# A change to a kernel

A Trainium2 kernel in raw Bass. Each change is traced through the code before it is run; then its result is given, and at the end why.

## The inputs

From the reference program:

~~~python
D_MODEL = 1024
BATCH = 1
SEQ = 256
DEPTH = 2
HEAD_DIM = 64
N_HEADS_A = 8
N_HEADS_B = 8
MOBA_BLOCK = 256
MOBA_TOPK = 3
MOBA_QCHUNK = 32
DILATED_PAIRS = ((128, 1), (512, 4), (2048, 16))
BAND_BLOCK = 128
ROPE_THETA = 10000.0
GDN_QK_HEADS = 8
GDN_V_HEADS = 16
GDN_HEAD_DIM = 128
GDN_CONV = 4
GDN_CHUNK = 64
N_EXPERTS = 32
N_GROUPS = 4
EXPERTS_PER_GROUP = N_EXPERTS // N_GROUPS
TOP_K = 2
D_FF_EXPERT = 512
MOE_BLOCK = 256
LN_EPS = 1e-5
NORM_EPS = 1e-6
NEG = -1e30
N_EVEN = (DEPTH + 1) // 2
N_ODD = DEPTH // 2
AB_HEADS = N_HEADS_A + N_HEADS_B
AB_IN = 3 * AB_HEADS * HEAD_DIM
AB_OUT = AB_HEADS * HEAD_DIM
GDN_QK = GDN_QK_HEADS * GDN_HEAD_DIM
GDN_V = GDN_V_HEADS * GDN_HEAD_DIM
GDN_CONV_CH = 2 * GDN_QK + GDN_V
GDN_IN = GDN_CONV_CH + GDN_V + 2 * GDN_V_HEADS
DEEPNORM_ALPHA = (2.0 * DEPTH) ** 0.25
DEEPNORM_BETA = (8.0 * DEPTH) ** -0.25
kernel_name = "moba_dilated_gdn_grouped_moe_deepnorm"
f32 = jnp.float32
_drawn_inputs = setup_inputs
def setup_inputs(seed: int = 0) -> dict:
    key = jax.random.key(seed)
    ks = jax.random.split(key, 20)
    def nrm(k, shape, scale):
        return jax.random.normal(k, shape, f32) * scale
    beta = DEEPNORM_BETA
    dt = jnp.exp(jax.random.uniform(ks[6], (N_ODD, GDN_V_HEADS), f32, math.log(1e-3), math.log(1e-1)))
    return {
        "x": nrm(ks[0], (BATCH, SEQ, D_MODEL), 1.0),
        "ab_w_in": nrm(ks[1], (N_EVEN, D_MODEL, AB_IN), D_MODEL ** -0.5),
        "ab_w_out": nrm(ks[2], (N_EVEN, AB_OUT, D_MODEL), beta * AB_OUT ** -0.5),
        "gdn_w_in": nrm(ks[3], (N_ODD, D_MODEL, GDN_IN), D_MODEL ** -0.5),
        "gdn_conv_w": nrm(ks[4], (N_ODD, GDN_CONV, GDN_CONV_CH), GDN_CONV ** -0.5),
        "gdn_a_log": jnp.log(jax.random.uniform(ks[5], (N_ODD, GDN_V_HEADS), f32, 1.0, 16.0)),
        "gdn_dt_bias": dt + jnp.log(-jnp.expm1(-dt)),
        "gdn_norm_g": 1.0 + nrm(ks[7], (N_ODD, GDN_HEAD_DIM), 0.02),
        "gdn_w_out": nrm(ks[8], (N_ODD, GDN_V, D_MODEL), beta * GDN_V ** -0.5),
        "mix_ln_g": 1.0 + nrm(ks[9], (DEPTH, D_MODEL), 0.02),
        "mix_ln_b": nrm(ks[10], (DEPTH, D_MODEL), 0.02),
        "router_w": nrm(ks[11], (D_MODEL, N_EXPERTS), D_MODEL ** -0.5),
        "router_bias": nrm(ks[12], (N_EXPERTS,), 0.01),
        "moe_w1": nrm(ks[13], (DEPTH, N_EXPERTS, D_MODEL, D_FF_EXPERT), D_MODEL ** -0.5),
        "moe_w3": nrm(ks[14], (DEPTH, N_EXPERTS, D_MODEL, D_FF_EXPERT), D_MODEL ** -0.5),
        "moe_w2": nrm(ks[15], (DEPTH, N_EXPERTS, D_FF_EXPERT, D_MODEL), beta * D_FF_EXPERT ** -0.5),
        "ffn_ln_g": 1.0 + nrm(ks[16], (DEPTH, D_MODEL), 0.02),
        "ffn_ln_b": nrm(ks[17], (DEPTH, D_MODEL), 0.02),
    }
def setup_inputs(seed=0):
    import zlib
    import numpy as np
    out = dict(_drawn_inputs(seed))
    spreads = {}
    factors = {'gdn_norm_g': 8.0}
    for name, (base, spread) in spreads.items():
        noise = np.random.default_rng([zlib.crc32(name.encode()), seed]).standard_normal(out[name].shape)
        drawn = base * np.exp(spread * noise) if base else spread * noise
        out[name] = __import__('jax').numpy.asarray(drawn.astype(out[name].dtype))
    for name, factor in factors.items():
        out[name] = (out[name] * factor).astype(out[name].dtype)
    return out
~~~

## The kernel

This version passes the check below. Parts that the changes do not touch are left out, as marked.

~~~python
from contextlib import ExitStack
import numpy as np
import concourse.bass as bass
from concourse import mybir
F32 = mybir.dt.float32
BF16 = mybir.dt.bfloat16
I32 = mybir.dt.int32
U32 = mybir.dt.uint32
U8 = mybir.dt.uint8
ALU = mybir.AluOpType
ACT = mybir.ActivationFunctionType
AX = mybir.AxisListType.X
P = 128
D = 1024
SEQ = 256
NT = SEQ // P
DJ = D // P
HALF = 512
ALPHA = (2.0 * 2) ** 0.25
LN_EPS = 1e-5
NEG = -1e30
DH = 64
HEADS = 16
PAIRS = HEADS // 2
ATT_SCALE = DH ** -0.5
GH = 8
C = 64
NC_ = SEQ // C
GD = 128
GDN_SCALE = GD ** -0.5
NORM_EPS = 1e-6
TAPS = 4
QKV_CH = 4096
Z_BANKS = (0, 1, 4, 5)
ROW_BANKS = (2, 4)
LEVELS = 6
NE = 32
NG = 4
EG = NE // NG
FF = 512
CAP = 64
PASSES = SEQ // CAP
NIT = PASSES * NE
OWN_HEAD, OWN_STEP, OWN_LAST = 7, 7, 2
RING = 6
UNIT_ATT = 0
UNIT_MOE0 = UNIT_ATT + 8
UNIT_GDN = UNIT_MOE0 + 3 * NE
UNIT_MOE1 = UNIT_GDN + 16
UNITS = UNIT_MOE1 + 3 * NE
COLS = {}
# ... lines 52 to 56 left out
N_CONST = _at
# ... lines 58 to 60 left out
    def put(name, value):
        a, w = COLS[name]
        out[:, a:a + w] = value
# ... lines 64 to 86 left out
    def __init__(self, eng, sem):
        self.eng, self.sem, self.n, self.loop = eng, sem, 0, None
    def __call__(self, ins):
        ins.then_inc(self.sem, 1)
        self.n += 1
    def wait(self):
        self.eng.wait_ge(self.sem, self.n if self.loop is None else self.loop + self.n)
    def link(self, ins):
        self(ins)
        self.wait()
def build(nc, a, out):
    with ExitStack() as ctx:
        def sb(name, shape, dt=F32):
            return ctx.enter_context(nc.sbuf_tensor(name, shape, dt))
        def sem(name):
            return ctx.enter_context(nc.semaphore(name))
# ... lines 103 to 106 left out
        arena = sb("arena", [P, 72 * 256])
# ... lines 108 to 118 left out
        psum = [ctx.enter_context(nc.psum_tensor(f"bank{i}", [P, HALF], F32)) for i in range(8)]
        def k(name):
            at, w = COLS[name]
            return const[:, at:at + w]
        ident = k("ident")
        def area(kb, shape, dt=F32, size=4):
            n = int(np.prod(shape)) * size // 4
            at = int(kb * 256)
            v = arena[:, at:at + n]
            if dt != F32:
                v = v.bitcast(dt)
            if len(shape) == 1:
                return v
            names = "abcde"[:len(shape)]
            sizes = {n_: s for n_, s in zip(names[1:], shape[1:])}
            return v.rearrange(f"p ({' '.join(names)}) -> p {' '.join(names)}", **sizes)
# ... lines 135 to 160 left out
        def scratch(shape, dt=F32):
            nonlocal route_at
            n = int(np.prod(shape)) // (2 if dt == BF16 else 1)
            view = area(route_at / 256, shape, dt, 2 if dt == BF16 else 4)
            route_at += n
            return view
# ... lines 167 to 186 left out
        ty = area(48, [4, NC_, P])
# ... lines 188 to 203 left out
        gcol = sb("gcol", [P, 8, NC_ * GH])
# ... lines 205 to 216 left out
        own_act, own_dve = sem("own_act"), sem("own_dve")
# ... lines 218 to 230 left out
        cv_ps, xc_sb, cv_sb, ce_sb, si_sb, sq_sb, ss_ps, qk_sb, vt_ps, vt_sb = (
            sem(n) for n in ("cv_ps", "xc_sb", "cv_sb", "ce_sb", "si_sb", "sq_sb", "ss_ps", "qk_sb", "vt_ps", "vt_sb"))
        row_ps, dm_sb, dt_sb, kk_ps, att_sb = (sem(n) for n in ("row_ps", "dm_sb", "dt_sb", "kk_ps", "att_sb"))
        ly_ps, ly_sb, tl_ps, tri_sb, tt_ps, tt_sb = (
            sem(n) for n in ("ly_ps", "ly_sb", "tl_ps", "tri_sb", "tt_ps", "tt_sb"))
# ... lines 236 to 239 left out
        ss_sb, rms_sb = sem("ss_sb"), sem("rms_sb")
# ... lines 241 to 261 left out
        def moe_sems(name):
            return [sem(f"{name}_{s}") for s in ("pick", "gathered", "xe", "gpt", "w1_used", "h_ps", "sig", "hm", "hT_ps",
                                                 "hT", "y_ps", "y", "own", "scattered")]
# ... lines 265 to 269 left out
        def rows(w, cols):
            return w[:, cols].rearrange("(p j) n -> p j n", j=DJ)
        def tiles(w, cols):
            return w[:, cols].rearrange("(c p) n -> p c n", p=P)
        def expert_parts(layer, e):
            w1 = a["moe_w1"][layer, bass.ds(e, 1)].rearrange("a (p j) f -> (a p) j f", j=DJ)
            w3 = a["moe_w3"][layer, bass.ds(e, 1)].rearrange("a (p j) f -> (a p) j f", j=DJ)
            w2 = a["moe_w2"][layer, bass.ds(e, 1)].rearrange("a (h p c) n -> (a p) h (c n)", h=2, c=2)
            return w1, w3, w2
        def w2_view(slot):
            return ring[:, slot].rearrange("p (h q) n -> p h (q n)", h=2).rearrange("p h (c n) -> p h c n", c=2)
# ... lines 281 to 296 left out
            def load(u, src):
                if u >= RING:
                    sp.wait_ge(*consumed(u - RING))
                sp.dma_start(ring[:, u % RING], src).then_inc(slot_full[u % RING], 16)
            def part(m, slot):
                dst = ring[:, slot]
                return dst.rearrange("p (h q) n -> p h (q n)", h=2) if m == 2 else dst
# ... lines 304 to 358 left out
        def _(pool):
            def load_ln(n, g, b):
                pool.dma_start(lnp[:, 0], g.partition_broadcast(P)).then_inc(ln_in, 16)
                pool.dma_start(lnp[:, 1], b.partition_broadcast(P)).then_inc(ln_in, 16)
            def parts(layer):
                for t in range(NT):
                    pool.wait_ge(part_act, 4 * layer + t + 1)
                    nc.gpsimd.tensor_tensor(out=res[:, t].rearrange("p (j q) -> p j q", j=DJ),
                                            in0=x[:, t].rearrange("p (q j) -> p j q", j=DJ), in1=xs[:, t, 0],
                                            op=ALU.subtract).then_inc(left_sb, 1)
                for t in range(NT):
                    pool.wait_ge(part_act, 4 * layer + 2 + t + 1)
                    nc.gpsimd.tensor_tensor(out=xs[:, t, 2], in0=res[:, t].rearrange("p (j q) -> p j q", j=DJ),
                                            in1=xs[:, t, 1], op=ALU.subtract).then_inc(xs_sb, 1)
            nc.gpsimd.memset(zeros_b[:], 0.0).then_inc(init, 1)
            nc.gpsimd.memset(flag[:], 0).then_inc(init, 1)
            nc.gpsimd.memset(eps[:], NORM_EPS).then_inc(init, 1)
            load_ln(0, a["mix_ln_g"][0], a["mix_ln_b"][0])
            pool.dma_start(levels_in, a["levels"].rearrange("p (n q) -> p n q", n=LEVELS)).then_inc(small_in, 16)
            pool.dma_start(rw[:], a["router_w"].rearrange("(p j) e -> p j e", j=DJ)).then_inc(small_in, 16)
            pool.dma_start(rbias[:], a["router_bias"].partition_broadcast(P)).then_inc(small_in, 16)
# ... lines 380 to 397 left out
            for h in range(GH):
                if h == 4:
                    pool.wait_ge(tr2_ps, 16)
                nc.gpsimd.tensor_copy(triT[:, h % 4], ident.unsqueeze(1).to_broadcast([P, NC_, P])).then_inc(init, 1)
            pool.wait_ge(tl_ps, 2 * (LEVELS - 1) * 4)
            load_ln(2, a["mix_ln_g"][1], a["mix_ln_b"][1])
            pool.wait_ge(x_ready, 6)
# ... lines 405 to 407 left out
        def _(pe):
            mm, transpose = nc.tensor.matmul, nc.tensor.transpose
            zeros_row = zeros_b[:].unsqueeze(1).to_broadcast([P, 4, P])
            def slot_ready(u):
                pe.wait_ge(slot_full[u % RING], 16 * (u // RING + 1))
            def transpose_x(n):
                for t in range(NT):
                    if n:
                        pe.wait_ge(x_ready, 2 * (n - 1) + 1 + t)
                        pe.wait_ge(mix_ps, 4 * n)
                        pe.wait_ge(y_sb, 2 * n)
                    for b in range(4):
                        for jj in range(2):
                            j = 2 * b + jj
                            last = transpose(psum[b][:, jj * SEQ + t * P:jj * SEQ + (t + 1) * P], x[:, t, j::DJ], ident)
                        if t:
                            last.then_inc(xT_ps, 1)
# ... lines 425 to 445 left out
                def transpose_qk(n):
                    i = qk.index(n)
                    for t in range(NT):
                        pe.wait_ge(rope_sb, 2 * i + t + 1)
                        if i:
                            pe.wait_ge(qkT_sb, 2 * (i - 1) + t + 1)
                        for q in range(4):
                            last = transpose(psum[6 + t][:, q * P:(q + 1) * P], qk_tok[:, t, q * P:(q + 1) * P], ident)
                        last.then_inc(tr_ps, 1)
# ... lines 455 to 460 left out
                def scores(h):
                    e, pair, bank = h % 2, h // 2, psum[h % 2]
                    if h >= 2:
                        pe.wait_ge(s_read, h - 1)
                    part = slice(e * DH, (e + 1) * DH)
                    mm(bank[:, 0:P], qkT[part, 0, pair, 0:P], qkT[part, 1, pair, 0:P], start=True, stop=True)
                    mm(bank[:, P:3 * P], qkT[part, 0, pair, P:SEQ], qkT[part, 1, pair, :],
                       start=True, stop=True).then_inc(s_ps, 1)
                def transpose_p(h):
                    pe.wait_ge(p_sb, h + 1)
                    if h >= 2:
                        pe.wait_ge(pT_sb, h - 1)
                    for q in range(3):
                        last = transpose(psum[2 + h % 2][:, q * P:(q + 1) * P], s_sb[:, h % 4, q * P:(q + 1) * P], ident)
                    last.then_inc(pT_ps, 1)
                def values(h):
                    e, pair = h % 2, h // 2
                    pe.wait_ge(pT_sb, h + 1)
                    if pair >= 2:
                        pe.wait_ge(oT_sb, pair - 1)
                    o = psum[4 + pair % 2][e * DH:(e + 1) * DH]
                    col = slice(h * DH, (h + 1) * DH)
                    mm(o[:, 0:SEQ], vtk[:, 0, col], pT[:, h % 2, 0:SEQ], start=True, stop=False)
                    mm(o[:, P:SEQ], vtk[:, 1, col], pT[:, h % 2, SEQ:3 * P], start=False, stop=True).then_inc(o_ps, 1)
# ... lines 485 to 501 left out
            def router(layer):
# ... lines 503 to 521 left out
                mm(r[:, 2 * NE:3 * NE], ones_b[:], both_b[:, 1], start=False, stop=True).then_inc(rank_ps, 1)
            def gather(s, b, wait):
                pe.wait_ge(s.pick, wait + s.e)
                for j in range(DJ):
                    for t in range(NT):
                        for part in range(3):
                            mm(psum[4][:, j * CAP:(j + 1) * CAP], xs[:, t, part, j], pick[:, b, t],
                               start=(t == 0 and part == 0), stop=(t == NT - 1 and part == 2))
                for t in range(NT):
                    last = transpose(psum[5][:, t * P:(t + 1) * P],
                                     gpick[:, b, t].rearrange("p d s -> p (d s)"), ident)
                last.then_inc(s.gathered, 1)
            def scatter(s, b, wait):
                pe.wait_ge(s.y, wait + s.g)
                pe.wait_ge(s.gpt, wait + s.g)
                for t in range(NT):
                    for h in range(2):
                        part = slice(h * CAP, (h + 1) * CAP)
                        last = mm(psum[2 * h + t][:], gpT[part, b, t], y_e[part], start=False, stop=False,
                                  skip_group_check=True)
                return last
# ... lines 543 to 580 left out
            def moe(layer, u0):
                router(layer)
                pe.wait_ge(xs_sb, 2 * (layer + 1))
                pe.wait_ge(flag_sb, layer + 1)
                experts(fast[layer], slot_full, NE, u0)
                over = pe.value_load(flag[0:1, layer, 0:1])
                with pe.If(over > CAP):
                    experts(more[layer], more_full[layer], NIT - NE, 0)
                with pe.Else():
                    pe.nop()
                for b in (0, 2, 1, 3):
                    mm(psum[b][:], zeros_b[:], zeros_row, start=False, stop=True).then_inc(mix_ps, 1)
            def gdn():
# ... lines 594 to 609 left out
                def squares(m):
                    pe.wait_ge(sq_sb, m + 1)
                    if m >= 2:
                        pe.wait_ge(ss_sb, m // 2 * 2)
                    mm(psum[2 + 2 * (m % 2)][:], k("ones"), sq[:, m % 2].rearrange("p a b -> p (a b)"), start=True,
                       stop=True).then_inc(ss_ps, 1)
                def v_tokens(m):
                    h = m - 8
                    pe.wait_ge(si_sb, m + 1)
                    if h >= 2:
                        pe.wait_ge(vt_sb, h - 1)
                    for c in range(NC_):
                        last = transpose(psum[6 + m % 2][:, c * P:(c + 1) * P], vT[:, m % 2, c].rearrange("p e i -> p (e i)"), ident)
                    last.then_inc(vt_ps, 1)
                def decay_rows(half):
                    for n in range(4):
                        h = 4 * half + n
                        bank = psum[ROW_BANKS[half] + n][:].rearrange("p (c e i) -> p c e i", c=NC_, e=2)
                        for e in range(2):
                            last = mm(bank[:, :, e], ident[0:16, 2 * h + e:2 * h + e + 1].to_broadcast([16, P]),
                                      gcT[:], start=True, stop=True)
                        last.then_inc(row_ps, 1)
                for n in range(18):
                    if n < 16:
                        project(n)
                    if n == 0:
                        pe.wait_ge(gdn_in, 80)
                        transpose(psum[7][:, 0:P], cw_in, ident).then_inc(cw_ps, 1)
                        for j in range(DJ):
                            last = mm(psum[3][0:48, 0:SEQ], wba[:, j], xT[:, j], start=(j == 0), stop=(j == DJ - 1))
                        last.then_inc(ba_ps, 1)
                    if n == 12:
                        pe.wait_ge(ss_sb, 8)
                        pe.wait_ge(col_sb, 1)
                        decay_rows(0)
                    if 3 <= n < 11:
                        squares(n - 3)
                    if n >= 10:
                        v_tokens(n - 2)
                    if n == 4:
                        pe.wait_ge(gc_sb, 1)
                        for w in range(2):
                            src = gT[0:16, 2] if w else gcT[:]
                            for c in range(NC_):
                                for e in range(2):
                                    last = mm(psum[3][e * C:(e + 1) * C, (w * NC_ + c) * GH:(w * NC_ + c + 1) * GH],
                                              src[:, c * C:(c + 1) * C], ident[0:16, e:16:2], start=True, stop=True)
                        last.then_inc(col_ps, 1)
                pe.wait_ge(qk_sb, 8)
                pe.wait_ge(vt_sb, 8)
                pe.wait_ge(dt_sb, 8)
                for half in range(2):
# ... lines 662 to 677 left out
                    for lv in range(1, LEVELS):
# ... lines 679 to 684 left out
                        for n in range(4):
# ... lines 686 to 689 left out
                            for c in range(NC_):
                                left, right = (ty, triT) if lv == LEVELS - 1 else (triT, ty)
                                last = mm(psum[4 + n][:, c * P:(c + 1) * P], left[:, n, c], right[:, n, c], start=True,
                                          stop=True)
                            last.then_inc(tl_ps, 1)
                        if lv < LEVELS - 1:
                            for n in range(4):
# ... lines 697 to 701 left out
                    if half == 0:
                        pe.wait_ge(tri_sb, (LEVELS - 1) * 4)
                        decay_rows(1)
                    for n in range(4):
# ... lines 706 to 710 left out
                    pe.wait_ge(kt_sb, 4 * half + 4)
                    pe.wait_ge(tri_sb, (half + 1) * (LEVELS - 1) * 4)
                    def read_state(g):
                        c, n = g // 4, g % 4
                        h = 4 * half + n
                        G = half * 16 + g
# ... lines 717 to 728 left out
                    def solve(g):
                        c, n = g // 4, g % 4
                        G = half * 16 + g
                        if c:
                            pe.wait_ge(r_sb, G + 1)
                        if g >= 2:
                            pe.wait_ge(vd_sb, G - 1)
                            pe.wait_ge(vn_sb, G - 1)
                        rhs = rres[:, g % 2] if c else vtok[:, 0, 4 * half + n]
                        mm(psum[2 + g % 2][:, 0:P], triT[:, n, c], rhs, start=True, stop=True).then_inc(tr2_ps, 1)
                    def finish(g):
                        c, n = g // 4, g % 4
                        G = half * 16 + g
# ... lines 742 to 793 left out
            def gated_transpose(i):
                zz, cp = i // 2, i % 2
                pe.wait_ge(og_sb, i + 1)
                if i >= 2:
                    pe.wait_ge(gt_sb, i - 1)
                for hh in range(2):
                    for cc in range(2):
                        last = transpose(psum[2 + i % 2][:, (2 * hh + cc) * P:(2 * hh + cc + 1) * P],
                                         vtok[:, 2 * cp + cc, 2 * zz + hh], ident)
                last.then_inc(gt_ps, 1)
# ... lines 804 to 808 left out
        def _(act):
            do = nc.scalar.activation
            own = Own(act, own_act)
            def copy(o, i, **kw):
                return do(o, i, ACT.Copy, **kw)
            def inverse_root(n):
                for t in range(NT):
                    var, r = spread[:, t, 0:1], spread[:, t, 1:2]
                    act.wait_ge(var_sb, 2 * n + t + 1)
                    own.link(do(r, var, ACT.Ln))
                    do(r, r, ACT.Exp, scale=-0.5).then_inc(rstd_sb, 1)
            def evacuate_xT(n):
                for b in range(4):
                    act.wait_ge(xT_ps, 4 * n + b + 1)
                    copy(xT[:, 2 * b:2 * b + 2], psum[b][:].rearrange("p (j t) -> p j t", j=2)).then_inc(xT_sb, 1)
            def attention():
                evacuate_xT(0)
                def evacuate_qkT(i):
                    g, w = i // 2, i % 2
                    for t in range(NT):
                        act.wait_ge(tr_ps, 2 * i + t + 1)
                        copy(qkT[:, w, 4 * g:4 * g + 4, t * P:(t + 1) * P],
                             psum[6 + t][:].rearrange("p (q t) -> p q t", q=4)).then_inc(qkT_sb, 1)
# ... lines 832 to 866 left out
                def experts(s, steps):
                    with act.Fori(0, steps) as n:
                        act.wait_ge(s.gathered, n + (1 + s.e))
                        copy(xeT.rearrange("p j s -> p (j s)"), psum[4][:]).then_inc(s.xe, 1)
                        act.wait_ge(s.h_ps, n + (1 + s.e))
                        do(eh, psum[5][:, 0:SEQ], ACT.Tanh, scale=0.5).then_inc(s.sig, 1)
                        act.wait_ge(s.hT_ps, n + (1 + s.e))
                        copy(hT.rearrange("p c g s -> p (c g s)"), psum[6][:, 0:SEQ]).then_inc(s.hT, 1)
# ... lines 875 to 881 left out
            def gdn():
                evacuate_xT(2)
                def decays(half, n):
                    h = 4 * half + n
                    rowv = psum[ROW_BANKS[half] + n][:].rearrange("p (c e i) -> p c e i", c=NC_, e=2)
                    act.wait_ge(dm_sb, h + 1)
                    do(sdec[:, h], rowv[:, :, :, C - 1], ACT.Exp).then_inc(dt_sb, 1)
                    do(ty[:, n], ty[:, n], ACT.Exp).then_inc(dt_sb, 1)
                    if n == 3:
                        dec = gcol[:, 5].rearrange("p (c h) -> p c h", h=GH)[:, :, 4 * half:4 * half + 4]
                        do(dec, dec, ACT.Exp).then_inc(dec_exp, 1)
                for n in range(18):
# ... lines 894 to 917 left out
                        act.wait_ge(si_sb, m + 1)
                        if m >= 2:
                            act.wait_ge(ss_ps, m - 1)
                        do(sq[:, m % 2], gq[:, m // 4, 2 * (m % 4):2 * (m % 4) + 2], ACT.Square).then_inc(sq_sb, 1)
                    if 4 <= n < 12 and n % 2 == 0:
                        m = n - 4
                        if m:
                            act.wait_ge(qk_sb, m)
                        for i in range(2):
                            act.wait_ge(ss_ps, m + i + 1)
                            own(do(rn[:, i].rearrange("p a b -> p (a b)"), psum[2 + 2 * i][:], ACT.Ln, bias=eps[:],
                                   scale=0.25))
                        own.wait()
                        for i in range(2):
                            do(rn[:, i], rn[:, i], ACT.Exp, scale=-0.5).then_inc(ss_sb, 1)
                    if n == 5:
                        act.wait_ge(col_sb, 1)
                        do(gcol[:, 2], gcol[:, 0], ACT.Exp).then_inc(col_exp, 1)
                    if n == 14:
                        for h in range(4):
                            decays(0, h)
                    if n >= 10:
                        h = n - 10
                        act.wait_ge(vt_ps, h + 1)
                        copy(vtok[:, :, h], psum[6 + h % 2][:].rearrange("p (c d) -> p c d", c=NC_),
                             scale=0.5).then_inc(vt_sb, 1)
                for half in range(2):
                    for lv in range(LEVELS):
                        for n in range(4 if lv else 0):
                            act.wait_ge(ly_ps, (half * (LEVELS - 1) + lv - 1) * 4 + n + 1)
                            if lv == 1:
                                act.wait_ge(att_sb, 4 * half + n + 1)
                            copy(ty[:, n].rearrange("p c i -> p (c i)"), psum[n][:]).then_inc(ly_sb, 1)
                        for n in range(4 if lv < LEVELS - 1 else 0):
                            act.wait_ge(tt_ps, (half * (LEVELS - 1) + lv) * 4 + n + 1)
                            dst = triT if lv else tri
                            copy(dst[:, n].rearrange("p c i -> p (c i)"), psum[n][:]).then_inc(tt_sb, 1)
                    for n in range(4):
                        if half == 0:
# ... lines 957 to 959 left out
                    for g in range(17):
                        G = half * 16 + g
                        c, n = g // 4, g % 4
                        u = c * GH + 4 * half + n
                        if g >= 1:
# ... lines 965 to 969 left out
                            if g1 >= 2:
                                act.wait_ge(ao_ps, G1 - 1)
                                act.wait_ge(vd_sb, G1 - 1)
                            copy(vnew[:, g1 % 2], psum[2 + g1 % 2][:, 0:P], scale=gcol[:, 1, u:u + 1]).then_inc(vn_sb, 1)
                        if g < 16 and g >= 4:
                            u = g // 4 * GH + 4 * half + g % 4
                            act.wait_ge(r_sb, G + 1)
                            if g >= 6:
                                act.wait_ge(ao_sb, G - 1)
                            copy(oq[:, g % 2], psum[g % 2][:, 0:P], scale=gcol[:, 3, u:u + 1]).then_inc(oq_sb, 1)
                act.wait_ge(ao_sb, 32)
                for u in range(32):
                    c, h = u // GH, u % GH
                    if u:
                        own.wait()
                    own(do(zt[:, 0, 0:P], vtok[:, c, h], ACT.Square, accum_out=gcol[:, 7, u:u + 1]))
                own.wait()
                own.link(do(gcol[:, 7], gcol[:, 7], ACT.Ln, bias=eps[:], scale=1.0 / GD))
                do(gcol[:, 7], gcol[:, 7], ACT.Exp, scale=-0.5).then_inc(rms_sb, 1)
                for i in range(10):
                    if i < 8:
# ... lines 991 to 1016 left out
        def _(dve):
            v = nc.vector
            own = Own(dve, own_dve)
            def layer_norm(n):
                def summed(t, h):
                    return psum[2 * h + t][:] if n % 2 else y[:, t, h * HALF:(h + 1) * HALF]
                def gained(t):
                    for h in range(2):
                        col = slice(h * HALF, (h + 1) * HALF)
                        ins = v.scalar_tensor_tensor(out=y[:, t, col], in0=summed(t, h), scalar=mv[:, t, 0:1],
                                                     in1=lnp[:, 0, col], op0=ALU.subtract, op1=ALU.mult)
                        if n % 2 and h:
                            ins.then_inc(y_sb, 1)
                            dve.wait_ge(y_sb, 2 * n + t + 1)
                        else:
                            own(ins)
                def scaled(t):
                    var, r, w = (spread[:, t, i:i + 1] for i in range(3))
                    dve.wait_ge(rstd_sb, 2 * n + t + 1)
                    own.link(v.tensor_tensor(out=w, in0=r, in1=r, op=ALU.mult))
                    own.link(v.tensor_tensor(out=w, in0=w, in1=var, op=ALU.mult))
                    own.link(v.tensor_scalar(out=w, in0=w, scalar1=-0.5, scalar2=1.5, op0=ALU.mult, op1=ALU.add))
                    own.link(v.tensor_tensor(out=r, in0=r, in1=w, op=ALU.mult))
                    v.scalar_tensor_tensor(out=x[:, t], in0=y[:, t], scalar=r, in1=lnp[:, 1], op0=ALU.mult,
                                           op1=ALU.add).then_inc(x_ready, 1)
                dve.wait_ge(ln_in, 32 * (n + 1))
                for t in range(NT):
                    for h in range(2):
                        dve.wait_ge(mix_ps, 4 * n + (4 if n % 2 else 2 * t + h + 1))
                        col = slice(h * HALF, (h + 1) * HALF)
                        if n % 2 == 0:
# ... lines 1048 to 1054 left out
                        own(v.bn_stats(stats[:, t, h], summed(t, h)))
                    own.wait()
                    own.link(v.bn_aggr(mv[:, t], stats[:, t]))
                    v.tensor_scalar(out=spread[:, t, 0:1], in0=mv[:, t, 1:2], scalar1=LN_EPS, scalar2=None,
                                    op0=ALU.add).then_inc(var_sb, 1)
                    gained(t)
                    if t == 0 and n % 2 == 0:
                        own.wait()
                        scaled(0)
                own.wait()
                for t in range(NT if n % 2 else 1):
                    scaled(t if n % 2 else 1)
            def attention():
# ... lines 1068 to 1095 left out
                for n in range(HEADS + 1):
                    if n < HEADS:
# ... lines 1098 to 1101 left out
                        v.scalar_tensor_tensor(out=s_sb[:, b], in0=psum[n % 2][:, 0:384], scalar=-ATT_SCALE,
                                               in1=k("mask_a" if n < 8 else "mask_b"), op0=ALU.mult,
                                               op1=ALU.subtract).then_inc(s_read, 1)
                        dve.wait_ge(s_read, n + 1)
                        own(v.tensor_reduce(out=neg_max[:, b, 0:1], in_=s_sb[:, b, 0:P], axis=AX, op=ALU.min))
# ... lines 1107 to 1119 left out
            def route(layer):
                iota = k("iota")
                def over(view, n, at):
                    view = view.unsqueeze(at)
                    shape = list(view.shape)
                    shape[at] = n
                    return view.to_broadcast(shape)
# ... lines 1127 to 1131 left out
                for t in range(NT):
                    for g in range(NG):
                        own(v.max(out=top[:, t, g], in_=sel[:, t, g * EG:(g + 1) * EG]))
                own.wait()
                own.link(v.tensor_tensor(out=gsum[:, :, 0:NG], in0=top[:, :, :, 0], in1=top[:, :, :, 1], op=ALU.add))
                for t in range(NT):
                    own(v.max(out=m8[:, t], in_=gsum[:, t]))
                own.wait()
                for t in range(NT):
                    own(v.max_index(out=i8[:, t], in_max=m8[:, t], in_values=gsum[:, t]))
                own.wait()
                own.link(v.tensor_tensor(out=goh, in0=over(iota[:, 0:NG], NT, 1),
                                         in1=i8[:, :, 0:1].to_broadcast([P, NT, NG]), op=ALU.is_equal))
# ... lines 1145 to 1148 left out
                for t in range(NT):
                    own(v.max(out=m8[:, t], in_=ing[:, t]))
                own.wait()
                for t in range(NT):
                    own(v.max_index(out=i8[:, t], in_max=m8[:, t], in_values=ing[:, t]))
                own.wait()
                own.link(v.tensor_tensor(out=loh, in0=over(over(iota[:, 0:EG], 2, 1), NT, 1),
                                         in1=i8[:, :, 0:2].unsqueeze(3).to_broadcast([P, NT, 2, EG]), op=ALU.is_equal))
# ... lines 1157 to 1163 left out
                for t in range(NT):
                    own(v.tensor_scalar(out=gate[:, t, 0:NIT].rearrange("p (q e) -> p q e", e=NE),
                                        in0=over(t32[:, t], PASSES, 1), scalar1=gs[:, t:t + 1], scalar2=None,
                                        op0=ALU.mult))
                own.wait()
                dve.wait_ge(rank_ps, layer + 1)
                own(v.tensor_reduce(out=cnt, in_=psum[6][:, 2 * NE:3 * NE], axis=AX, op=ALU.max))
# ... lines 1171 to 1176 left out
                v.tensor_copy(flag[:, layer, 0:1], cnt).then_inc(flag_sb, 1)
                own.wait()
            def experts(s, steps, base):
                o2 = Own(dve, s.own)
                o2.n = s.o
                def picks(n, b):
                    for t in range(NT):
                        at = pos[:, t, bass.ds(n + base, 1)]
                        o2(v.tensor_scalar(out=pick[:, b, t], in0=k("iota"), scalar1=at, scalar2=None, op0=ALU.is_equal))
                        ins = v.tensor_scalar(out=gpick[:, b, t], in0=k("iota").unsqueeze(1).to_broadcast([P, 2, CAP]),
                                              scalar1=at, scalar2=gate[:, t, bass.ds(n + base, 1)],
                                              op0=ALU.is_equal, op1=ALU.mult)
                        o2(ins)
                    o2.wait()
                    dve.sem_inc(s.pick, 1)
                o2(v.memset(y_e, 0.0))
# ... lines 1193 to 1225 left out
            def moe(layer):
                route(layer)
                experts(fast[layer], NE, 0)
                dve.wait_ge(flag_sb, layer + 1)
                over = dve.value_load(flag[0:1, layer, 0:1])
                with dve.If(over > CAP):
                    dve.wait_ge(fast[layer].scattered, 1 + fast[layer].runs)
                    experts(more[layer], NIT - NE, NE)
                with dve.Else():
                    dve.nop()
                layer_norm(1 + 2 * layer)
            def gdn():
# ... lines 1238 to 1240 left out
                own.link(v.tensor_scalar(out=gT[hi, 0], in0=psum[3][hi, 0:SEQ], scalar1=ab[hi, 0:1], scalar2=None,
                                         op0=ALU.add))
                own.link(v.tensor_scalar(out=gT[hi, 1], in0=gT[hi, 0], scalar1=-1.0, scalar2=None, op0=ALU.mult))
                v.tensor_tensor(out=gT[hi, 1], in0=gT[hi, 0], in1=gT[hi, 1], op=ALU.min).then_inc(ba_ab, 1)
                dve.wait_ge(ba_exp, 2)
                own(v.tensor_scalar(out=ab[hi, 3:4], in0=ab[hi, 2:3], scalar1=-1.0, scalar2=None, op0=ALU.mult))
                own.link(v.tensor_scalar(out=gT[0:16, 2], in0=gT[0:16, 4], scalar1=1.0, scalar2=None, op0=ALU.add))
                own(v.reciprocal(gT[0:16, 2], gT[0:16, 2]))
                dve.wait_ge(ba_sp, 1)
                own.link(v.scalar_tensor_tensor(out=gT[hi, 0], in0=gT[hi, 0], scalar=0.0, in1=gT[hi, 1], op0=ALU.max,
                                                op1=ALU.add))
                own.link(v.tensor_scalar(out=gT[0:16, 3], in0=gT[hi, 0], scalar1=ab[hi, 3:4], scalar2=None, op0=ALU.mult))
                for c in range(NC_):
                    col = slice(c * C, (c + 1) * C)
                    own(v.tensor_tensor_scan(out=gcT[:, col], data0=k("ones")[0:16, 0:C], data1=gT[0:16, 3, col],
                                             initial=0.0, op0=ALU.mult, op1=ALU.add))
                own.wait()
                dve.sem_inc(gc_sb, 1)
                def decays(half):
                    for n in range(4):
                        h = 4 * half + n
                        dve.wait_ge(row_ps, h + 1)
                        if half:
                            dve.wait_ge(tl_ps, (LEVELS - 1) * 4)
                        bank = psum[ROW_BANKS[half] + n]
                        for c in range(NC_):
                            u = c * GH + h
                            own(v.scalar_tensor_tensor(out=ty[:, n, c], in0=bank[:, c * P:(c + 1) * P],
                                                       scalar=gcol[:, 0, u:u + 1], in1=k("decay_mask"),
                                                       op0=ALU.subtract, op1=ALU.add))
                        rowv = bank[:].rearrange("p (c e i) -> p c e i", c=NC_, e=2)
                        for e in range(2):
                            part = slice(e * C, (e + 1) * C)
                            own(v.tensor_tensor(out=gcol[part, 5].rearrange("p (c h) -> p c h", h=GH)[:, :, h],
                                                in0=rowv[part, :, e, C - 1],
                                                in1=gcol[part, 0].rearrange("p (c h) -> p c h", h=GH)[:, :, h],
                                                op=ALU.subtract))
                        own.wait()
                        dve.sem_inc(dm_sb, 1)
                dve.wait_ge(cw_sb, 1)
                for n in range(18):
                    if n < 16:
                        b = n % 2
                        dve.wait_ge(xc_sb, n + 1)
                        if n >= 2:
                            dve.wait_ge(si_sb, n - 1)
                        for tap in range(TAPS):
                            for i in range(2):
                                ch = 2 * n + i
                                wt = cw[:, tap * 32 + ch:tap * 32 + ch + 1]
                                src = xc[:, b, i, tap:tap + SEQ]
                                if tap == 0:
                                    own(v.tensor_scalar(out=cv[:, b, i], in0=src, scalar1=wt, scalar2=None, op0=ALU.mult))
                                else:
                                    own(v.scalar_tensor_tensor(out=cv[:, b, i], in0=src, scalar=wt, in1=cv[:, b, i],
                                                               op0=ALU.mult, op1=ALU.add))
                            own.wait()
                        dve.sem_inc(cv_sb, 1)
                    if 1 <= n <= 16:
# ... lines 1300 to 1304 left out
                                                   scalar=1.0, in1=cv[:, b], op0=ALU.add, op1=ALU.mult
                                                   ).then_inc(si_sb, 1)
                        else:
                            if m >= 10:
                                dve.wait_ge(vt_ps, m - 9)
                            for e in range(2):
                                own(v.scalar_tensor_tensor(out=vT[:, b, :, e], scalar=1.0,
                                                           in0=ce[:, b, e].rearrange("p (c i) -> p c i", c=NC_),
                                                           in1=cv[:, b, e].rearrange("p (c i) -> p c i", c=NC_),
                                                           op0=ALU.add, op1=ALU.mult))
                            own.wait()
                            dve.sem_inc(si_sb, 1)
                    if 5 <= n < 13 and n % 2:
                        for m in (n - 5, n - 4):
                            dve.wait_ge(ss_sb, m + 1)
                            dst = gq[:, m // 4, 2 * (m % 4):2 * (m % 4) + 2]
                            v.scalar_tensor_tensor(out=dst, in0=dst, scalar=0.5, in1=rn[:, m % 2], op0=ALU.mult,
                                                   op1=ALU.mult).then_inc(qk_sb, 1)
                    if n == 13:
                        decays(0)
                    if n == 4:
                        dve.wait_ge(col_ps, 1)
                        own.link(v.tensor_copy(gcol[:, 0:2].rearrange("p w u -> p (w u)"), psum[3][:, 0:64]))
                        dve.sem_inc(col_sb, 1)
                    if n == 6:
                        dve.wait_ge(col_exp, 1)
                        own(v.tensor_scalar(out=gcol[:, 3], in0=gcol[:, 2], scalar1=GDN_SCALE, scalar2=None, op0=ALU.mult))
                        own(v.tensor_scalar(out=gcol[:, 4], in0=gcol[:, 2], scalar1=-1.0, scalar2=None, op0=ALU.mult))
                        own(v.tensor_scalar(out=gcol[:, 6], in0=gcol[:, 1], scalar1=-1.0, scalar2=None, op0=ALU.mult))
                        own.wait()
                for half in range(2):
                    if half:
                        dve.wait_ge(ao_sb, 16)
                    def decayed(n, w):
                        products = psum[4 + n][:].rearrange("p (c w i) -> p c w i", c=NC_, w=2)
                        for c in range(NC_):
                            u = c * GH + 4 * half + n
                            own(v.scalar_tensor_tensor(out=(att, nlt)[w][:, n, c].rearrange("p (e i) -> p e i", e=2),
                                                       in0=ty[:, n, c].rearrange("p (e i) -> p e i", e=2),
                                                       scalar=(GDN_SCALE, gcol[:, 6, u:u + 1])[w],
                                                       in1=products[:, c, w].unsqueeze(1).to_broadcast([P, 2, C]),
                                                       op0=ALU.mult, op1=ALU.mult))
                        own.wait()
                    for n in range(4):
                        h = 4 * half + n
                        dve.wait_ge(dt_sb, 2 * h + 2)
                        dve.wait_ge(kk_ps, h + 1)
                        decayed(n, 1)
                        dve.wait_ge(init, 7 + h)
                        v.copy_predicated(triT[:, n], levels[:, 0].unsqueeze(1).to_broadcast([P, NC_, P]),
                                          nlt[:, n]).then_inc(tri_init, 1)
                    for n in range(4):
                        decayed(n, 0)
                        dve.sem_inc(att_sb, 1)
                    for lv in range(1, LEVELS):
                        for n in range(4):
                            dve.wait_ge(tl_ps, (half * (LEVELS - 1) + lv - 1) * 4 + n + 1)
                            dst = triT if lv == LEVELS - 1 else tri
                            v.copy_predicated(dst[:, n], levels[:, lv].unsqueeze(1).to_broadcast([P, NC_, P]),
                                              psum[4 + n][:].rearrange("p (c i) -> p c i", c=NC_)).then_inc(tri_sb, 1)
                    if half == 0:
                        decays(1)
                    dve.wait_ge(dec_exp, half + 1)
                    own.link(v.memset(state, 0.0))
                    for g in range(18):
                        if g < 16 and g // 4:
                            c, n = g // 4, g % 4
                            u = c * GH + 4 * half + n
                            dve.wait_ge(ks_ps, half * 12 + g - 4 + 1)
                            if g >= 2:
                                dve.wait_ge(tr2_ps, half * 16 + g - 1)
                            v.scalar_tensor_tensor(out=rres[:, g % 2], in0=psum[g % 2][:, P:2 * P],
                                                   scalar=gcol[:, 4, u:u + 1], in1=vtok[:, c, 4 * half + n],
                                                   op0=ALU.mult, op1=ALU.add).then_inc(r_sb, 1)
                        elif g < 16:
                            dve.sem_inc(r_sb, 1)
                        if 1 <= g <= 16:
                            g1 = g - 1
                            c, n = g1 // 4, g1 % 4
                            u = c * GH + 4 * half + n
                            dve.wait_ge(vn_sb, half * 16 + g1 + 1)
                            if c < NC_ - 1:
                                if g1 >= 2:
                                    dve.wait_ge(su_ps, half * 12 + g1 - 1)
                                v.tensor_scalar(out=vdec[:, g1 % 2], in0=vnew[:, g1 % 2],
                                                scalar1=gcol[:, 5, u:u + 1], scalar2=None, op0=ALU.mult).then_inc(vd_sb, 1)
                            else:
                                dve.sem_inc(vd_sb, 1)
                        if g >= 2:
# ... lines 1394 to 1398 left out
                            if c:
                                dve.wait_ge(oq_sb, half * 12 + g2 - 4 + 1)
                                v.tensor_tensor(out=dst, in0=psum[4 + g2 % 2][:, 0:P], in1=oq[:, g2 % 2],
                                                op=ALU.add).then_inc(ao_sb, 1)
                            else:
                                v.tensor_copy(dst, psum[4 + g2 % 2][:, 0:P]).then_inc(ao_sb, 1)
                            if c < NC_ - 1:
                                dve.wait_ge(su_ps, half * 12 + g2 + 1)
                                for e in range(2):
                                    own(v.scalar_tensor_tensor(out=state[:, 2 * n + e], in0=state[:, 2 * n + e],
                                                               scalar=sdec[:, 4 * half + n, c, e:e + 1],
                                                               in1=psum[6 + e][:, 0:P], op0=ALU.mult, op1=ALU.add))
                                own.wait()
                                dve.sem_inc(st_sb, 1)
                dve.wait_ge(rms_sb, 1)
# ... lines 1414 to 1434 left out
_INPUTS = ("x", "ab_w_in", "ab_w_out", "gdn_w_in", "gdn_conv_w", "gdn_a_log", "gdn_dt_bias", "gdn_norm_g", "gdn_w_out",
           "mix_ln_g", "mix_ln_b", "router_w", "router_bias", "moe_w1", "moe_w3", "moe_w2", "ffn_ln_g", "ffn_ln_b")
def kernel(**inputs):
# ... lines 1438 to 1443 left out
    aps = {name: nc.dram_tensor(f"in_{name}", v.shape, mybir.dt.from_np(v.dtype), kind="ExternalInput").ap()
           for name, v in arrays.items()}
    out = nc.dram_tensor("out", (1, SEQ, D), F32, kind="ExternalOutput").ap()
# ... lines 1447 to 1450 left out
~~~

## The check

Each version is built for the chip and then run in the instruction-level simulator with its race detector on. The run must end, and the outputs must be finite and agree with the reference within bounds. A version can fail by a data race, a semaphore race, a deadlock, NaN or inf, wrong values, a read of memory that it has not written, or a refusal by the build. The simulator fills memory that was never written with NaN and refuses most reads of bytes that still belong to an earlier tile.

## Change 1, to the kernel above

~~~diff
--- before.py
+++ after.py
@@ -638,7 +638,7 @@
                         for j in range(DJ):
                             last = mm(psum[3][0:48, 0:SEQ], wba[:, j], xT[:, j], start=(j == 0), stop=(j == DJ - 1))
                         last.then_inc(ba_ps, 1)
-                    if n == 12:
+                    if n == 11:
                         pe.wait_ge(ss_sb, 8)
                         pe.wait_ge(col_sb, 1)
                         decay_rows(0)
@@ -933,9 +933,8 @@
                     if n == 5:
                         act.wait_ge(col_sb, 1)
                         do(gcol[:, 2], gcol[:, 0], ACT.Exp).then_inc(col_exp, 1)
-                    if n == 14:
-                        for h in range(4):
-                            decays(0, h)
+                    if 12 <= n < 16:
+                        decays(0, n - 12)
                     if n >= 10:
                         h = n - 10
                         act.wait_ge(vt_ps, h + 1)
@@ -1256,27 +1255,26 @@
                                              initial=0.0, op0=ALU.mult, op1=ALU.add))
                 own.wait()
                 dve.sem_inc(gc_sb, 1)
-                def decays(half):
-                    for n in range(4):
-                        h = 4 * half + n
-                        dve.wait_ge(row_ps, h + 1)
-                        if half:
-                            dve.wait_ge(tl_ps, (LEVELS - 1) * 4)
-                        bank = psum[ROW_BANKS[half] + n]
-                        for c in range(NC_):
-                            u = c * GH + h
-                            own(v.scalar_tensor_tensor(out=ty[:, n, c], in0=bank[:, c * P:(c + 1) * P],
-                                                       scalar=gcol[:, 0, u:u + 1], in1=k("decay_mask"),
-                                                       op0=ALU.subtract, op1=ALU.add))
-                        rowv = bank[:].rearrange("p (c e i) -> p c e i", c=NC_, e=2)
-                        for e in range(2):
-                            part = slice(e * C, (e + 1) * C)
-                            own(v.tensor_tensor(out=gcol[part, 5].rearrange("p (c h) -> p c h", h=GH)[:, :, h],
-                                                in0=rowv[part, :, e, C - 1],
-                                                in1=gcol[part, 0].rearrange("p (c h) -> p c h", h=GH)[:, :, h],
-                                                op=ALU.subtract))
-                        own.wait()
-                        dve.sem_inc(dm_sb, 1)
+                def decays(half, n):
+                    h = 4 * half + n
+                    dve.wait_ge(row_ps, h + 1)
+                    if half:
+                        dve.wait_ge(tl_ps, (LEVELS - 1) * 4)
+                    bank = psum[ROW_BANKS[half] + n]
+                    for c in range(NC_):
+                        u = c * GH + h
+                        own(v.scalar_tensor_tensor(out=ty[:, n, c], in0=bank[:, c * P:(c + 1) * P],
+                                                   scalar=gcol[:, 0, u:u + 1], in1=k("decay_mask"),
+                                                   op0=ALU.subtract, op1=ALU.add))
+                    rowv = bank[:].rearrange("p (c e i) -> p c e i", c=NC_, e=2)
+                    for e in range(2):
+                        part = slice(e * C, (e + 1) * C)
+                        own(v.tensor_tensor(out=gcol[part, 5].rearrange("p (c h) -> p c h", h=GH)[:, :, h],
+                                            in0=rowv[part, :, e, C - 1],
+                                            in1=gcol[part, 0].rearrange("p (c h) -> p c h", h=GH)[:, :, h],
+                                            op=ALU.subtract))
+                    own.wait()
+                    dve.sem_inc(dm_sb, 1)
                 dve.wait_ge(cw_sb, 1)
                 for n in range(18):
                     if n < 16:
@@ -1320,8 +1318,10 @@
                             dst = gq[:, m // 4, 2 * (m % 4):2 * (m % 4) + 2]
                             v.scalar_tensor_tensor(out=dst, in0=dst, scalar=0.5, in1=rn[:, m % 2], op0=ALU.mult,
                                                    op1=ALU.mult).then_inc(qk_sb, 1)
-                    if n == 13:
-                        decays(0)
+                    if n == 11:
+                        dve.wait_ge(qk_sb, 8)
+                    if 11 <= n < 15:
+                        decays(0, n - 11)
                     if n == 4:
                         dve.wait_ge(col_ps, 1)
                         own.link(v.tensor_copy(gcol[:, 0:2].rearrange("p w u -> p (w u)"), psum[3][:, 0:64]))
@@ -1362,8 +1362,8 @@
                             dst = triT if lv == LEVELS - 1 else tri
                             v.copy_predicated(dst[:, n], levels[:, lv].unsqueeze(1).to_broadcast([P, NC_, P]),
                                               psum[4 + n][:].rearrange("p (c i) -> p c i", c=NC_)).then_inc(tri_sb, 1)
-                    if half == 0:
-                        decays(1)
+                    for n in range(0 if half else 4):
+                        decays(1, n)
                     dve.wait_ge(dec_exp, half + 1)
                     own.link(v.memset(state, 0.0))
                     for g in range(18):
~~~

### Trace

1. The diff, hunk by hunk.
 - PE: `decay_rows(0)` moves from trip 12 to trip 11. It writes banks 2 to 5, waits `ss_sb` and `col_sb`, and increments `row_ps`.
 - Act: four `decays(0, h)` at trip 14 become one per trip, 12 to 15. They touch banks 2 to 5, `sdec`, `ty`, `dt_sb`, `dec_exp`.
 - DVE: `decays(half)` becomes `decays(half, n)`, the same body without the loop. It touches `ty`, `gcol[:, 5]`, `dm_sb`.
 - DVE: `decays(0)` at trip 13 becomes one head per trip, 11 to 14, with a new `dve.wait_ge(qk_sb, 8)` at 11.
 - DVE: `decays(1)` becomes a loop of four calls, only when `half` is 0.

2. PE hunk, banks. Are banks 2 and 4 free at trip 11? `squares(m)` writes `psum[2 + 2 * (m % 2)]`. Its guard `3 <= n < 11` makes the last call `squares(7)` at n=10, so no later squares call shares these banks. Act reads them with Ln at n=4, 6, 8, 10 for m=0, 2, 4, 6. Each pair then runs `own.wait()` and two Exps that increment `ss_sb`, giving 2, 4, 6, 8. `pe.wait_ge(ss_sb, 8)` is thus met only after the last Ln of banks 2 and 4 has completed.

3. Banks 3 and 5. Bank 3 holds `ba` from n=0 and the columns from n=4. DVE copies columns 0 to 63 with `own.link` before `sem_inc(col_sb, 1)`, and PE waits `col_sb` 1. The gate rows of `ba` were read before `gc_sb`, on which the n=4 matmuls wait. Bank 5 has no printed use in these trips. `project` is left out; its bank choice cannot be read. The former rows already sat in banks 2 to 5 while projects 13 to 15 ran, and the shift adds project 12 to that set. `v_tokens` uses banks 6 and 7.

4. Can PE at trip 11 hang? It needs `ss_sb` 8, from Act trip 10. Act there waits `qk_sb` 6, which DVE reaches at trip 9 (n=5, 7, 9 give 2, 4, 6), and `ss_ps` 8, which PE reaches at trip 10. Neither needs PE past trip 10. Then `v_tokens(9)` needs `si_sb` 10, from DVE trip 10, which comes before any decay. Forward progress holds on the printed lines.

5. DVE trip 11. `dve.wait_ge(xc_sb, 12)` needs Act's trip-11 output, fed by `project(11)`, issued before `decay_rows(0)`. The m=10 branch waits `vt_ps` 1, from PE trip 10. The qk block with m=6, 7 waits `ss_sb` 7 and 8, then raises `qk_sb` to 8. Only after that block comes `dve.wait_ge(qk_sb, 8)`, so the wait is met by instructions already issued. `decays(0, 0)` needs `row_ps` 1, raised by PE at trip 11 after step 4's waits. No cycle.

6. Act trip 12. `decays(0, 0)` waits `dm_sb` 1, posted at the end of DVE trip 11. Could DVE trip 11 need Act beyond its head of trip 12? Its printed waits ask for `xc_sb` 12, `ss_sb` 8, `vt_ps` 1 and `row_ps` 1, none from Act trip 12. The `ce` wait lies in omitted lines, and the Act counterpart is omitted too, but those lines precede the decay call in Act's trip. Middle trip: Act 13 wants `dm_sb` 2 from DVE 12. Last: Act 15 wants `dm_sb` 4 from DVE 14. The lag stays one trip; DVE 12 to 14 ask for `xc_sb` 13 to 15, which Act produces ahead of the decay call of trips 12 to 14. Whether the omitted Act code contains a wait on a later DVE event cannot be seen.

7. `v_tokens` and `vtok`. On Act the copy `vt_ps h+1` follows the decay in trips 12 to 15. PE at trip 14 calls `v_tokens(12)`, h=4, and waits `vt_sb` 3, from Act trip 12. That is gated by `dm_sb` 1 only. At PE trip 17, h=7 wants `vt_sb` 6, Act trip 15, gated by `dm_sb` 4 from DVE trip 14. DVE trip 14, with m=13, wants `vt_ps` 4 from PE trip 13. The chain descends and ends.

8. What lies under `ty`? `ty = area(48, [4, NC_, P])` is 4·4·128·4 = 8192 bytes, at arena KiB 48 to 56. The rest of the map is left out. Which buffers stop being used between the new first write (DVE 11) and the old (DVE 13)? `rn` does, in trip 11; `sq` stops just before, at trip 10. `rn` is last read by the two DVE ops of trip 11; the new `qk_sb` 8 wait covers their completion, and their `ss_sb` 8 wait covers Act's last write. `sq` is last read by `squares(7)`; matmuls complete in program order as the Trainium skill's TensorE page states, and Act's Ln waited `ss_ps` 8 before `ss_sb` 8. `xc`, `cv`, `ce` and `vT` continue past trip 13, so they were live beside `ty` before as well; their addresses are unseen.

9. PSUM collisions. The skill's PSUM page says two engines on one bank and quadrant at once collide, reads included. DVE reads bank 2 after `row_ps` 1 while PE writes bank 3: different banks. Act reads bank 2+n only after `dm_sb` n+1, which DVE posts after `own.wait()`; DVE then moves to bank 3+n. Act is never on DVE's bank.

10. `ty` and `gcol` after the split. DVE writes `ty[:, n]`; Act exponentiates it after `dm_sb`. Other heads' slices are disjoint. Act's in-place exp of `gcol[:, 5]` runs at n=3 only, after `dm_sb` 4, so all four columns exist. `gcol[:, 0]` comes from DVE trip 4, linked.

11. Does the release for kk still hold? PE waits `dt_sb` 8 after its loop; four decays at two increments each give 8. DVE's `2 * h + 2` is 8 for h=3. The kk matmuls rewrite banks 4 to 7 only after every row read. The sum is unchanged.

12. `decays(1, n)`. `range(0 if half else 4)` gives 4 trips for half 0 and none for half 1, the old condition. `row_ps` 5 to 8 and `tl_ps` 20 are the same; the parameter `n` shadows the outer variable harmlessly, and the next loops reassign it.

13. Weighing. No printed line yields a hang or race. The riskiest access is DVE's first `ty` write at trip 11 over buffers just retired; `dve.wait_ge(qk_sb, 8)` with `ss_sb` 8 closes it for `rn` and `sq`. The remaining doubt is the unseen arena map, the omitted Act lines and `project`. The forecast is a pass.

Verdict before the run: it passes the check (chance of passing: 85 in 100).

### Result

The version passed the check.

## Why change 1 passed

A near version failed with a data race:

~~~text
RaceCondition: Single-core race (core 0)
WRITE(arena) without proper synchronization with prior op READ(arena) which is DVE instruction #610, but this WRITE is only synchronized with DVE instructions through #609.
Prior Instruction I-6758 : DVE TensorScalarPtr wait:S[ss_sb]>=7 out=[dt.float32@arena_set+3072:[[18432, 128], [1, 512]]] in=[dt.float32@arena_set+3072:[[18432, 128], [1, 512]], 0.5, dt.float32@arena_set+12544:[[18432, 128], [1, 512]]] op0=AluOpType.mult reverse0=False op1=AluOpType.mult reverse1=False apply_transpose=False is_tensor_scalar_addr=False is_scalar_tensor_tensor=True is_tensor_tensor_scan=False negate_second_output=False  update:S[qk_sb]++1
[cut]
~~~

From that version to this one:

~~~diff
--- before.py
+++ after.py
@@ -1319,4 +1319,6 @@
                             v.scalar_tensor_tensor(out=dst, in0=dst, scalar=0.5, in1=rn[:, m % 2], op0=ALU.mult,
                                                    op1=ALU.mult).then_inc(qk_sb, 1)
+                    if n == 11:
+                        dve.wait_ge(qk_sb, 8)
                     if 11 <= n < 15:
                         decays(0, n - 11)
~~~

The break could most easily come at trip 11, where `decays(0, 0)` now follows the last `gq` scaling directly. `ty` is `area(48, ...)`, so it begins at arena element 12288 and spans 2048 elements. The message places the operand `rn[:, 0]` at 12544, 512 elements long, so it overlaps `ty[:, 0]` (12288 to 12799) and `ty[:, 1]`.

The near version lacks only `if n == 11: dve.wait_ge(qk_sb, 8)`. Its message names the read as the DVE instruction with `S[ss_sb]>=7` and `S[qk_sb]++1`, which is m=6. The write is cut; it is likely the first `ty` write that reaches element 12544. The message says that write is synchronized only through #609, while the read is #610.

With the wait, `qk_sb` reaches 8 only when both the m=6 and m=7 scalings have completed. In the old kernel the decays stood at trip 13, so the `own.wait()` calls of trip 12 likely covered those reads.

The rule comes from the message: a DVE write over bytes that an earlier DVE instruction reads needs a wait or an explicit drain covering that read. The VectorE skill page measures read-after-write, not this write-after-read, so harm on a chip from the near version is not run and not settled.

The trace in hindsight. Step 8 decided it: it named `rn` as the retiring buffer and `qk_sb` 8 as its cover. The message confirms the overlap that the step could not see. One false wording: step 7, "gated by `dm_sb` 1 only"; the h=2 copy also waits `vt_ps` 3, and its chain still ends. Step 6's list of DVE trip-11 waits leaves out `si_sb` 10 and `qk_sb` 8, both raised by DVE itself. Steps 3, 6, 8 and 11 rested partly on left-out lines: `project`, the Act body, the arena map and the bank rewrites. The pass settles those doubts for the simulator's run, not for a chip.

To carry over. When a block that writes a shared arena moves earlier on the same engine, check which buffers lie under it and whether a wait covers the last instruction that reads them, since waits passed on the old path may no longer stand between.
